# A change to a kernel

A Trainium2 kernel in Tile. Each change is traced through the code before it is run; then its result is given, and at the end why.

## The inputs

From the reference program:

~~~python
D_MODEL = 1024
BATCH = 1
SEQ = 256
DEPTH = 2
GRID_W = 64
CTX_LEN = 256
Q_BLOCK = 128
ROPE_THETA = 10000.0
NORM_EPS = 1e-6
N_MOD = 6
GQA_HEADS = 8
GQA_KV_HEADS = 2
GQA_GROUP = GQA_HEADS // GQA_KV_HEADS
GQA_HEAD_DIM = 64
GQA_WIDTH = GQA_HEADS * GQA_HEAD_DIM
LRU_WIDTH = 512
LRU_BLOCKS = 8
LRU_BLOCK_W = LRU_WIDTH // LRU_BLOCKS
CONV_WIDTH = 4
CONV_PAD = (1, 2)
LRU_C = 8.0
MLA_HEADS = 8
MLA_NOPE = 64
MLA_ROPE = 32
MLA_V = 64
MLA_Q_LORA = 384
MLA_KV_LORA = 256
MLA_WIDTH = MLA_HEADS * MLA_V
N_BRANCHES = 3
IN_WIDTHS = (GQA_WIDTH, GQA_KV_HEADS * GQA_HEAD_DIM, GQA_KV_HEADS * GQA_HEAD_DIM, LRU_WIDTH, LRU_WIDTH,
             MLA_Q_LORA, MLA_KV_LORA, MLA_ROPE, N_BRANCHES * D_MODEL)
IN_WIDTH = sum(IN_WIDTHS)
N_EXPERTS = 16
N_GROUPS = 4
EXPERTS_PER_GROUP = N_EXPERTS // N_GROUPS
TOPK_GROUPS = 1
GROUP_SCORE_TOPK = 2
TOP_K = 2
EXPERT_FF = 512
ROUTED_SCALE = 1.0
kernel_name = 'hybrid_gqa_rglru_mla_moe_prefix'
~~~

The reference program's inputs, by name, type and shape:

~~~text
x: float32 [1, 256, 1024]
c: float32 [1, 1024]
ctx: float32 [1, 256, 1024]
c_ctx: float32 [1024]
w_mod: float32 [2, 1024, 6144]
b_mod: float32 [2, 6144]
norm_mix: float32 [2, 1024]
norm_ffn: float32 [2, 1024]
w_in: float32 [2, 1024, 5536]
gqa_q_norm: float32 [2, 64]
gqa_k_norm: float32 [2, 64]
conv_w: float32 [2, 4, 512]
conv_b: float32 [2, 512]
lru_w_a: float32 [2, 2, 8, 64, 64]
lru_b_a: float32 [2, 2, 512]
lru_w_i: float32 [2, 2, 8, 64, 64]
lru_b_i: float32 [2, 2, 512]
lru_lam: float32 [2, 2, 512]
mla_q_a_norm: float32 [2, 384]
mla_w_qb: float32 [2, 384, 768]
mla_kv_a_norm: float32 [2, 256]
mla_w_kvb: float32 [2, 256, 1024]
w_branch_attn: float32 [2, 512, 1024]
w_branch_lru: float32 [2, 512, 1024]
w_branch_mla: float32 [2, 512, 1024]
w_out: float32 [2, 1024, 1024]
router_w: float32 [1024, 16]
router_bias: float32 [16]
moe_w_gate: float32 [2, 16, 1024, 512]
moe_w_up: float32 [2, 16, 1024, 512]
moe_w_down: float32 [2, 16, 512, 1024]
final_norm: float32 [1024]
~~~

## The kernel

This version passes the check below. Parts that the changes do not touch are left out, as marked.

~~~python
import collections
import itertools
import math
from contextlib import ExitStack
import concourse.bass as bass
import concourse.tile as tile
from concourse import mybir
from concourse.bass import ds
F32 = mybir.dt.float32
F32R = mybir.dt.float32r
BF = mybir.dt.bfloat16
I32 = mybir.dt.int32
AF = mybir.ActivationFunctionType
OP = mybir.AluOpType
AX = mybir.AxisListType
PSUM = bass.MemoryType.PSUM
DRAM = bass.MemoryType.DRAM
D = 1024
KC = D // 128
NL = 2
EPS = 1e-6
NE = 16
# ... lines 23 to 25 left out
WG = 2048
SPLIT = 512
NS = 2
ND = NE - NS
DCAP = (192,) + (128,) * 4 + (64,) * 9
XB = (9, 7)
# ... lines 32 to 37 stand in the diff
XL = 9
XJ = 4
XR = XJ * NE * (XL + 4) + NE
FILL = ((0.5, 0.75, 0.5), (1.0, 1.75, 0.5))
_FIELDS = [
# ... lines 43 to 49 stand in the diff
    _OFF[_n] = (_o, _w)
    _o += _w
NCONST = _o
class Net:
    def __init__(self, tc, ins, out, ctx):
        self.tc, self.nc, self.I, self.out, self.ctx = tc, tc.nc, ins, out, ctx
        e = ctx.enter_context
        self.const = e(tc.tile_pool(name="const", bufs=1))
        self.small = e(tc.tile_pool(name="small", bufs=4))
        self.wp = e(tc.tile_pool(name="wp", bufs=4))
        self.ps = e(tc.tile_pool(name="ps", bufs=1, space=PSUM))
        self.dr = e(tc.tile_pool(name="dr", bufs=1, space=DRAM))
# ... lines 62 to 64 left out
        self.modAB, self.norms = {}, {}
        self.units, self.rate, self.credit = iter(()), 0, 0
        self.ready = collections.deque()
    def c(self, name):
        o, w = _OFF[name]
        return self.cp[:, o:o + w]
    def acc(self):
        return self.ps.tile([128, 512], F32, name="acc", bufs=4)
    def at(self):
        return self.ps.tile([128, 512], F32, name="at", bufs=2)
    def tp(self):
        return self.ps.tile([128, 512], F32, name="tp", bufs=2)
# ... lines 77 to 86 left out
    def copy(self, out, in_):
        self.flip ^= 1
        if self.flip:
            self.nc.scalar.copy(out, in_)
        else:
            self.nc.vector.tensor_copy(out, in_)
    def feed(self, rate, *units):
        self.drain()
        self.units, self.rate, self.credit = itertools.chain(*units), rate, 0.0
# ... lines 96 to 100 left out
    def drain(self):
        for _ in self.units:
            pass
    def mm3(self, acc, ah, al, bh, bl, start, stop):
        nc = self.nc
        nc.tensor.matmul(acc, ah, bh, start=start, stop=False)
        nc.tensor.matmul(acc, ah, bl, start=False, stop=False)
        nc.tensor.matmul(acc, al, bh, start=False, stop=stop)
# ... lines 109 to 118 left out
        h = self.sp.tile([128, SPLIT], F32R, name="wh")[:, :m * n].rearrange("p (m n) -> p m n", m=m)
# ... lines 120 to 126 left out
        for pair in ((2, 3), (0, 1)):
# ... lines 128 to 144 left out
    def proj_tok(self, ws, lh, ll, tiles, evac, first=0, pre=()):
# ... lines 146 to 175 left out
    def setup(self):
# ... lines 177 to 182 left out
        self.tri = const.tile([128, 128], BF, name="trib")
        nc.vector.tensor_copy(self.tri, self.c("tri"))
        self.ones = const.tile([128, 128], BF, name="onesb")
        nc.vector.memset(self.ones, 1.0)
        self.one = self.c("iota")[:, 1:2]
        self.rb = const.tile([128, NE], F32, name="rb")
        nc.vector.tensor_scalar(self.rb, self.c("rbias"), 0.5, None, op0=OP.add)
        self.toki = const.tile([128, 4, 2], BF, name="toki")
        for t in range(4):
            nc.vector.memset(self.toki[:, t, 0:1], 128.0 * t)
            nc.vector.tensor_copy(self.toki[:, t, 1:2], self.c("tok"))
# ... lines 194 to 199 stand in the diff
            x = T.tile([128, 16], F32, name="lx")
            z = T.tile([128, 16], F32, name="lz")
            z2 = T.tile([128, 16], F32, name="lz2")
            s = T.tile([128, 16], F32, name="lser")
            lam = self.c("lam")
            nc.vector.tensor_scalar(s, lam, -1.0, None, op0=OP.mult)
            nc.vector.tensor_tensor(z, lam, s, op=OP.max)
            nc.scalar.activation(x, z, AF.Exp, scale=-1.0)
# ... lines 208 to 222 left out
    def mod_steps(self, l, g):
# ... lines 224 to 226 left out
        ps = self.at() if (l, g) == (0, 1) else self.acc()
# ... lines 228 to 234 left out
        row = bias
# ... lines 236 to 246 left out
        if g:
            X = self.const.tile([128, 2, 8], F32, name=f"mod{l}{g}")
# ... lines 249 to 264 left out
    def mod_row(self, dst, l, g, j0, s):
        t = self.modd[l][g - 1]
        src = bass.AP(tensor=t.tensor, offset=t.offset + (32 * j0 + s) * 512, ap=[[0, 128], [32 * 512, 2], [1, 512]])
        self.nc.gpsimd.dma_start(dst.rearrange("p (j n) -> p j n", j=2), src)
    def norm_r(self, x, junk):
        ss = self.small.tile([128, 1], F32, name="ss")
        self.nc.scalar.activation(junk, x, AF.Square, accum_out=ss)
        return self.rstd(ss, 1, D)
# ... lines 273 to 276 left out
    def first_in(self, hp, hh, hl):
        nc = self.nc
        xT = hp.tile([128, 8, 512], F32, name="xT")
# ... lines 280 to 303 left out
        def mod(c):
            ps = self.tp()
# ... lines 306 to 309 left out
            row = hp.tile([128, 512], F32, name="row", bufs=2)
# ... lines 311 to 321 left out
        def parts(n, w, k, m):
            h = hp.tile([128, m, w.shape[2]], F32R, name=f"{n}h", bufs=2)
            lo = hp.tile([128, m, w.shape[2]], F32R, name=f"{n}l", bufs=2)
            nc.scalar.copy(h, w[:, k:k + m])
            nc.vector.tensor_sub(lo, w[:, k:k + m], h.bitcast(F32))
            return h, lo
# ... lines 328 to 381 left out
        dr = hp.tile([128, 128], F32, name="dr", bufs=2)
# ... lines 383 to 404 left out
        for pr, (ha, hb) in enumerate(pairs):
            pts = {h: pool.tile([128, 4, 256], F32, name="pt", bufs=2) for h in (ha, hb)}
# ... lines 407 to 601 left out
        t1 = T.tile([128, 4, 32], F32, name="rm")
# ... lines 603 to 700 left out
    def branch(self, l, b, o, T, th, m, mh=None, ml=None, ws=None):
# ... lines 702 to 726 left out
    def after_mix(self, l, XP, tiles, mh, ml, x, h2, ws, oh=None):
        nc = self.nc
        nt = len(tiles)
        rt = self.routing_tiles(XP, l, nt)
        rw = self.c("rw").rearrange("p (k e) -> p k e", e=NE)
        with self.pool("am", side="left" if l else "right") as T:
            G = {}
            xT = {1: T.tile([128, 8, 256], F32, name="xT")} if l else {}
            def rows(s):
                g1 = T.tile([128, D], F32, name="g1")
                self.mod_row(g1, l, 1, 0, s)
                for t in (2 * s, 2 * s + 1):
                    nc.scalar.dma_start(x[t], self.xsrc(l, t))
                if l == 0:
                    A2, B2 = (T.tile([128, D], F32, name=n) for n in ("A2", "B2"))
                    self.mod_row(B2, l, 1, 2, s)
                    self.mod_row(A2, l, 2, 0, s)
                At, Bt = self.modAB[l, 2], self.modAB[l, 1]
                wr = T.tile([128, 8, 32], F32, name="wr")
                wb = T.tile([128, 8, NE], F32, name="wb")
                cl = T.tile([128, NE], F32, name="cl", bufs=2)
                full = [128, 8, NE]
                nc.vector.memset(wr, 0.0)
                nc.vector.tensor_mul(wr[:, :, :NE], rw, At[:, s, :, None].to_broadcast(full))
                nc.vector.tensor_mul(wb, rw, Bt[:, s, :, None].to_broadcast(full))
                a = self.at()
                nc.tensor.matmul(a[:, :128], self.one.to_broadcast([128, 128]), wb.rearrange("p k e -> p (k e)"),
                                 start=True, stop=True)
                nc.vector.tensor_reduce(cl, a[:, :128].rearrange("p (k e) -> p e k", e=NE), axis=AX.X, op=OP.add)
                G[s] = (g1, wr, cl) + ((A2, B2) if l == 0 else ())
            ssq = {}
            def proj(s, n):
                cols = slice(n * 512, (n + 1) * 512)
                def put(t, a):
                    y = T.tile([128, 512], F32, name="ytmp", bufs=2)
                    nc.vector.scalar_tensor_tensor(y, a, 0.5, G[s][0][:, cols], op0=OP.mult, op1=OP.mult)
                    nc.vector.tensor_add(x[t][:, cols], x[t][:, cols], y)
                    if n == 0:
                        ssq[t] = self.small.tile([128, 2], F32, name="ssq")
                    nc.scalar.activation(y, x[t][:, cols], AF.Square, accum_out=ssq[t][:, n:n + 1])
                self.proj_tok(ws[n], mh, ml, (2 * s, 2 * s + 1), put, tiles[0])
            def flip(s, n):
                if s not in xT:
                    xT[s] = T.tile([128, 8, 256], F32, name="xT")
# ... lines 771 to 776 left out
            def route(s):
# ... lines 778 to 794 left out
                nc.vector.tensor_reduce(lg, tp[:, :256].rearrange("p (t j e) -> p t e j", t=2, j=4)[:, :, :NE, :],
                                        axis=AX.X, op=OP.add)
# ... lines 797 to 818 left out
            if nt == 4:
# ... lines 820 to 830 left out
                self.ranks(T, rt, 0)
# ... lines 832 to 835 left out
                next(rt["pick"])
                self.ranks(T, rt, 2)
                mark(2)
            else:
                rows(1)
# ... lines 841 to 845 left out
                self.ranks(T, rt, 0)
        return rt
    def routing_tiles(self, pool, l, nt):
        r = {}
        r["r"] = pool.tile([128, nt], F32, name="rr")
        for n, w, dt in (("oh1", NE, F32), ("oh2", NE, F32), ("rk", NE, F32), ("rm", NE, F32), ("asg", NE, BF),
                         ("w1", 1, F32), ("w2", 1, F32)):
            r[n] = pool.tile([128, nt, w], dt, name="r" + n)
# ... lines 854 to 861 stand in the diff
        r["ctl"] = pool.tile([1, 1 + XL], I32, name="rctl")
        return r
    def choose(self, T, rt, lg, i0):
        nc = self.nc
        V = nc.vector
        t2 = slice(i0, i0 + 2)
        def tl(name, *shape):
            return T.tile([128, 2] + list(shape), F32, name="c" + name)
        sc, sel, th = tl("sc", NE), tl("sel", NE), tl("th", NE)
        nc.scalar.activation(th, lg, AF.Tanh, scale=0.5)
        V.scalar_tensor_tensor(sel, th, 0.5, self.rb[:, None, :].to_broadcast([128, 2, NE]), op0=OP.mult, op1=OP.add)
        ps, m1 = T.tile([128, 8, 6], F32, name="cps"), tl("m1", 4)
        s4 = sel.rearrange("p t (g e) -> p (t g) e", g=4)
        V.tensor_add(ps[:, :, 0:3], s4[:, :, 0:3], s4[:, :, 1:4])
        V.tensor_add(ps[:, :, 3:5], s4[:, :, 0:2], s4[:, :, 2:4])
        V.tensor_add(ps[:, :, 5:6], s4[:, :, 0:1], s4[:, :, 3:4])
        V.tensor_reduce(m1.rearrange("p t g -> p (t g)"), ps, axis=AX.X, op=OP.max)
        V.tensor_scalar(sc, th, 0.5, 0.5, op0=OP.mult, op1=OP.add)
        def first_max(src, n):
# ... lines 881 to 883 left out
            V.tensor_reduce(mx, src, axis=AX.X, op=OP.max)
            for i in range(2):
                V.scalar_tensor_tensor(cd[:, i, :n], src[:, i], mx[:, i:i + 1], self.c("adj")[:, NE - n:], op0=OP.is_ge,
                                       op1=OP.mult)
            V.tensor_reduce(fm, cd[:, :, :n], axis=AX.X, op=OP.max)
            return cd, fm
        def put(dst, cd, fm, n, op, f):
            for i in range(2):
                V.tensor_scalar(dst[:, i], cd[:, i, :n], fm[:, i:i + 1], f, op0=op, op1=OP.mult)
# ... lines 893 to 905 left out
        pr, w1, w2, tot = tl("pr", NE), tl("w1", 1), tl("w2", 1), tl("tot", 1)
        V.tensor_mul(pr, o1, sc)
        V.tensor_reduce(w1, pr, axis=AX.X, op=OP.add)
        V.tensor_mul(pr, o2, sc)
        V.tensor_reduce(w2, pr, axis=AX.X, op=OP.add)
        V.tensor_add(tot, w1, w2)
        V.reciprocal(tot, tot)
        V.tensor_mul(rt["w1"][:, t2], w1, tot)
        V.tensor_mul(rt["w2"][:, t2], w2, tot)
        if "idx" not in rt:
            V.tensor_mul(rt["we"], o1, rt["w1"].to_broadcast([128, 2, NE]))
            V.tensor_mul(pr, o2, rt["w2"].to_broadcast([128, 2, NE]))
            V.tensor_add(rt["we"], rt["we"], pr)
    def ranks(self, T, rt, i0):
        nc = self.nc
        V = nc.vector
        ps = self.at()
        for i in (i0, i0 + 1):
            o = ps[:, (i - i0) * NE:(i - i0 + 1) * NE]
            for j in range(i):
                nc.tensor.matmul(o, self.ones, rt["asg"][:, j], start=j == 0, stop=False)
            nc.tensor.matmul(o, self.tri, rt["asg"][:, i], start=i == 0, stop=True)
        t2 = slice(i0, i0 + 2)
        p3 = ps[:, :2 * NE].rearrange("p (t e) -> p t e", e=NE)
        V.scalar_tensor_tensor(rt["rm"][:, t2], p3, 1.0, rt["asg"][:, t2], op0=OP.add, op1=OP.mult)
        V.tensor_copy(rt["rk"][:, t2], p3)
    def tokens(self, oh, out, src):
        for t in range(4):
# ... lines 934 to 950 stand in the diff
            p = slice(i * 128 // n, (i + 1) * 128 // n)
            V.tensor_reduce(ws[p], ps[p, 5 * i + 2:5 * i + 5], axis=AX.X, op=OP.add)
    def extras(self, l, rt, cn, cap, big):
        nc = self.nc
        V = nc.vector
# ... lines 956 to 958 left out
        fg, on, po1, wv = (big[:, o + i * nb:o + (i + 1) * nb] for i in range(4))
# ... lines 960 to 966 left out
        V.tensor_tensor_scan(po1, on, fl1, 0.0, op0=OP.mult, op1=OP.add)
        p2 = big[:, :XL * nb].rearrange("p (i n) -> p i n", i=XL)
        ls = rt["ls"]
        for k in range(2):
            if k == 0:
                V.tensor_mul(wv, fl1, self.c("xe"))
# ... lines 973 to 976 left out
            for i in range(XL):
                V.scalar_tensor_tensor(p2[:, i], po1, float(i + 1), wv, op0=OP.is_equal, op1=OP.mult)
            V.tensor_reduce(ls[:, 1 + XL * k:1 + XL * (k + 1)], p2, axis=AX.X, op=OP.add)
        V.tensor_copy(ls[:, 0:1], po1[:, nb - 1:nb])
        V.tensor_copy(rt["ctl"], ls[0:1, :1 + XL])
    def counts(self, T, rt, nt):
        nc = self.nc
        ct = self.at()
        for i in range(nt):
            nc.tensor.matmul(ct[:, :NE], self.ones, rt["asg"][:, i], start=i == 0, stop=i == nt - 1)
# ... lines 987 to 993 left out
        self.extras(1, rt, cn, cap, big)
    def slots(self, T, P, rt):
        nc = self.nc
        V = nc.vector
        nt = 4
# ... lines 999 to 1010 stand in the diff
            oh = P.tile([128, nt * 128], BF, name="xoh", bufs=2).rearrange("p (t n s) -> p t n s", t=nt, n=n)
            V.tensor_tensor(oh, pl[:, None, None, :128 // n].to_broadcast(f4), src[:, :, :, None].to_broadcast(f4),
                            op=OP.is_equal)
            return oh.rearrange("p t n s -> p t (n s)")
        cn = self.counts(T, rt, nt)
        ps = self.at()[:, :2]
        self.tokens(marked(P, rt["rm"][:, :, 1:2]), ps, self.toki)
        ids = P.tile([128, 1], F32, name="ids")
        V.tensor_reduce(ids, ps, axis=AX.X, op=OP.add)
        V.tensor_copy(rt["idx1"], ids)
        yield
        ky = T.tile([128, NE], F32, name="xky")
        cm = T.tile([128, ND, ND], F32, name="xcm")
        pm = T.tile([128, ND, ND], F32, name="xpm")
        rk = T.tile([128, ND], F32, name="xrk")
        full = [128, ND, ND]
        V.scalar_tensor_tensor(ky, cn, float(NE), self.c("adj"), op0=OP.mult, op1=OP.add)
        kd = ky[:, NS:]
        V.tensor_tensor(cm, kd[:, None, :].to_broadcast(full), kd[:, :, None].to_broadcast(full), op=OP.is_gt)
        V.tensor_reduce(rk, cm, axis=AX.X, op=OP.add)
        V.tensor_tensor(pm, rk[:, :, None].to_broadcast(full), self.c("iota")[:, None, :ND].to_broadcast(full),
                        op=OP.is_equal)
        pt = pm.rearrange("p e q -> p q e")
        V.tensor_tensor(cm, pt, self.c("iota")[:, None, NS:].to_broadcast(full), op=OP.mult)
        V.tensor_reduce(rk, cm, axis=AX.X, op=OP.add)
        V.tensor_copy(rt["perm"], rk[0:1])
        P, big = yield
        rp = T.tile([128, nt, ND], F32, name="xrp")
        r2 = T.tile([128, nt, 2], F32, name="xr2")
        c4 = big[:, :nt * ND * ND].rearrange("p (t a b) -> p t a b", t=nt, a=ND)
        V.tensor_tensor(c4, pt[:, None].to_broadcast([128, nt, ND, ND]),
                        rt["rm"][:, :, None, NS:].to_broadcast([128, nt, ND, ND]), op=OP.mult)
        V.tensor_reduce(rp, c4, axis=AX.X, op=OP.add)
        V.tensor_scalar(r2[:, :, 0:1], rp[:, :, 0:1], -128.0, None, op0=OP.add)
        V.tensor_copy(r2[:, :, 1:2], rp[:, :, 11:12])
        we, pr = rt["we"], P.tile([128, nt, NE], F32, name="spr")
# ... lines 1047 to 1059 stand in the diff
        for bs in LISTED:
            listed(P, bs, ranks)
            P = yield
        T = P
        cap = T.tile([128, NE], F32, name="xcap")
        V.memset(cap[:, :NS], 128.0)
# ... lines 1066 to 1071 stand in the diff
        self.wi += 1
        return p.tile([128, WG], F32, name="w")
    def wload(self, src, k):
# ... lines 1075 to 1083 stand in the diff
        nc = self.nc
        nt = cols[0][0].shape[1]
        oh = T.tile([128, nt, 128], F32, name=name, bufs=1)
        pl = self.c("place")
        for t in range(nt):
            for i, (c, s) in enumerate(cols):
                n = s.stop - s.start
                if wt is None:
# ... lines 1092 to 1095 left out
    def pick(self, h2, oh, bank):
        nc = self.nc
        nt = len(h2)
        for k0 in (0, 4):
            tp = bank()
            for k in range(4):
                for t in range(nt):
                    nc.tensor.matmul(tp[:, k * 128:(k + 1) * 128], h2[t][:, (k0 + k) * 128:(k0 + k + 1) * 128],
                                     oh[:, t], start=t == 0, stop=t == nt - 1)
# ... lines 1105 to 1117 left out
    def full_x(self, T):
# ... lines 1119 to 1121 left out
        def put(k0, t3):
            nc.scalar.copy(xh[:, k0:k0 + 4], t3)
            nc.vector.tensor_sub(xl[:, k0:k0 + 4], t3, xh[:, k0:k0 + 4].bitcast(F32))
        return xh, xl, put
    def full_gather(self, T, T2, idx, *name):
        return self.full_turned(T, self.gather(T2, idx, 128, *name))
    def full_turned(self, T, xg):
        nc = self.nc
        xh, xl, put = self.full_x(T)
# ... lines 1131 to 1136 left out
    def full_in(self, T, x, ws, acc):
        nc = self.nc
        xh, xl = x
        ga, ua = acc(), acc()
        for a, w2 in ((ga, ws[0]), (ua, ws[1])):
            for k in range(8):
                h, lo = self.split(w2[k // 4][:, k % 4:k % 4 + 1])
                self.mm3(a, xh[:, k], xl[:, k], h[:, 0], lo[:, 0], k == 0, k == 7)
                self.fill()
        act = T.tile([128, 512], F32, name="act")
        nc.scalar.activation(act, ga, AF.Silu)
        nc.vector.tensor_mul(act, act, ua)
        return act
    def down(self, T, act, wd, acc):
# ... lines 1151 to 1159 left out
        ya = [acc(), acc()]
# ... lines 1161 to 1165 left out
    def half_gather(self, T, idx):
        nc = self.nc
        xg = self.gather(T, idx, 128)
        xT = T.tile([128, 8, 128], F32, name="xT", bufs=1)
# ... lines 1170 to 1175 left out
    def half_in(self, T, xT, ws, acc, mid=None):
# ... lines 1177 to 1196 left out
    def outputs(self, aT, wd, acc):
        ya = [acc(), acc()]
# ... lines 1199 to 1205 left out
    def places(self, T, cols, wt):
# ... lines 1207 to 1212 left out
        ot = T.tile([128, n, 128], F32R, name="ot", bufs=1)
# ... lines 1214 to 1222 left out
    def weighted(self, yh, yl, ya, w):
        nc = self.nc
        for n in range(2):
            nc.scalar.activation(yh[:, n], ya[n], AF.Copy, scale=w)
            nc.vector.scalar_tensor_tensor(yl[:, n], ya[n], w, yh[:, n].bitcast(F32), op0=OP.mult, op1=OP.subtract)
    def spread(self, ot, tok):
        self.nc.vector.tensor_tensor(ot, self.c("place")[:, None].to_broadcast([128, 4, 128]),
                                     tok[:, :, None].to_broadcast([128, 4, 128]), op=OP.is_equal)
        return ot
    def scatter(self, T, yh, yl, tok, put, ot=None):
        nc = self.nc
        ours = ot is None
        if ours:
            ot = self.spread(T.tile([128, 4, 128], F32R, name="ot", bufs=1), tok)
        for t in (2, 3, 0, 1):
            for n in range(2):
                a = self.at() if ours else self.acc()
                nc.tensor.matmul(a, ot[:, t], yh[:, n], start=True, stop=False)
                nc.tensor.matmul(a, ot[:, t], yl[:, n], start=False, stop=True)
                put(t, n, a)
                yield
    NAMES = ("moeg", "moeu", "moed")
    def expert_loads(self, l, wq):
# ... lines 1246 to 1250 left out
        else:
            order = [(m, e) for e in range(NS) for m in self.NAMES]
        return (self.wload(self.I[m][l, e, h], 2 if m in dn else 4) for m, e in order for h in range(2))
    def early(self, n):
        for _ in range(n):
            self.loaded.append(next(self.granules))
    def loads(self, n):
        return [self.loaded.popleft() if self.loaded else next(self.granules) for _ in range(n)]
# ... lines 1259 to 1261 left out
    def moe0(self, rt, x, h2, hs, wa):
        nc = self.nc
        eng = [mybir.EngineType.SP]
        with ExitStack() as st:
            e = st.enter_context
            w2, T = e(self.pool("w2", N0[1])), e(self.pool("moe", 2))
            self.wq += [w2] * N0[1]
            S = e(self.pool("sl"))
            P = hs.enter_context(self.pool("pk", side="right"))
            slots = self.slots(S, P, rt)
# ... lines 1272 to 1280 stand in the diff
                nc.vector.tensor_mul(z, a, g2[t // 2][:, c])
                (nc.vector if n else nc.gpsimd).tensor_tensor(x[t][:, c], x[t][:, c], z, op=OP.add)
            def put2(t, n, a):
# ... lines 1284 to 1301 stand in the diff
            xh, xl, place = self.full_x(T)
            next(slots)
            for k0, t3 in rt["pick"]:
                place(k0, t3)
            next(slots)
# ... lines 1307 to 1312 stand in the diff
            ya = self.down(T, act, ws[4:], self.acc)
# ... lines 1314 to 1320 stand in the diff
            out()
            ws = self.loads(6)
            act = self.full_in(T, (xh, xl), (ws[:2], ws[2:4]), self.acc)
            out(full(act, ws[4:], 10))
            for _ in range(2):
                slots.send(P)
            pk.close()
            pairs, parts = {}, {}
# ... lines 1329 to 1331 left out
            def half(act, b, i):
                def run():
                    if b not in parts:
                        parts[b] = T2.tile([128, 4, 128], F32, name="aT", bufs=1), []
                    aT, w = parts[b]
                    self.turned(aT, act, i)
                    w.append(i)
                    return self.outputs(aT, [downs[q][0] for q in MADE[b]], self.acc) if len(w) == 2 else None
                return run
            for p in ORDER:
# ... lines 1342 to 1345 left out
                ws = self.expert_at(0, ex, self.NAMES[:2])
                first = p in HALF and HALF[p][0] not in pairs
                if first:
                    ex0 = p, ex
                else:
                    for q, v in ([ex0] if p in HALF else []) + [(p, ex)]:
                        downs[q] = self.expert_at(0, v, self.NAMES[2:])
                new = []
                if p < 5:
                    act = self.full_in(T, self.full_gather(T, T2, rt["idx"][:, p:p + 1]), ws, self.acc)
                    new.append(full(act, downs[p][0], p))
                if p in HALF:
                    b, i = HALF[p]
                    if first:
                        pairs[b] = self.half_gather(T2, rt["idx"][:, b:b + 1])
# ... lines 1361 to 1375 stand in the diff
            fl = self.small.tile([128, 2], F32, name="ssq")
            gate = T.tile([128, 2, 512], F32, name="yh", bufs=1)
            g3 = [g.rearrange("p (n c) -> p n c", n=2) for g in g2]
            nc.vector.tensor_copy(fl[:, 0:1], rt["idx"][:, b:b + 1])
            nc.vector.tensor_scalar(fl[:, 1:2], fl[:, 0:1], 256.0, None, op0=OP.is_ge)
# ... lines 1381 to 1390 stand in the diff
            X = e(self.pool("ex"))
            ctl = rt["ctl"]
            cnt = self.counter(T2)
            self.wi, self.wq = 0, [w2] * N0[1] + [wa] * 5
            n = nc.values_load(ctl[0:1, 0:1], min_val=0, max_val=XB[0])
            with self.tc.For_i(0, n, 1) as i:
                ex = nc.values_load(ctl[0:1, ds(i + 1, 1)], engines=eng, min_val=0, max_val=NE - 1)
                wx = self.expert_at(0, ex)
                rc, wc = self.extra(X, rt, cnt, rt["we"])
                fs = [128, 4, 128]
                oh = X.tile(fs, BF, name="xoh")
                tw = X.tile([128, 4, 5], BF, name="xtw")
                ix, ws, tok = X.tile([128, 1], I32, name="ix"), X.tile([128, 1], F32, name="xw"), X.tile([128, 4], F32, name="xt")
                nc.vector.tensor_tensor(oh, self.c("place")[:, None].to_broadcast(fs), rc.to_broadcast(fs), op=OP.is_equal)
                nc.vector.tensor_copy(tw[..., :2], self.toki)
                self.parts(X, wc.rearrange("p t o -> p (t o)"), tw[..., 2:])
# ... lines 1407 to 1413 stand in the diff
                self.drain()
            self.feed(0, self.scatter(T, *last, None, put2, ot))
            self.drain()
    def counter(self, T):
        cnt = T.tile([128, 1], F32, name="cnt", bufs=1)
        self.nc.vector.memset(cnt, 0.0)
        return cnt
    def extra(self, T, rt, cnt, *weights):
        V = self.nc.vector
        ls = rt["ls"]
        nt = rt["rm"].shape[1]
        V.tensor_scalar(cnt, cnt, 1.0, None, op0=OP.add)
# ... lines 1426 to 1428 left out
        q2 = T.tile([128, nt, NE], F32, name="q2", bufs=1)
        V.tensor_scalar(s1, self.c("xi"), cnt, None, op0=OP.is_equal)
        for k in range(2):
            V.tensor_mul(s2, s1, ls[:, 1 + XL * k:1 + XL * (k + 1)])
            V.tensor_reduce(ev[:, k:k + 1], s2, axis=AX.X, op=OP.add)
        V.tensor_scalar(eo, self.c("iota"), ev[:, 0:1], None, op0=OP.is_equal)
        out = []
        for i, src in enumerate((rt["rm"],) + weights):
# ... lines 1437 to 1441 left out
    def moe1(self, rt, x):
        nc = self.nc
        V = nc.vector
        self.spx.close()
        At, Bt = self.modAB[1, 2], self.modAB[1, 1]
        with ExitStack() as st:
            e = st.enter_context
            w2, T = e(self.pool("w2", NW[2])), e(self.pool("moe", 2))
            self.wq += [w2] * NW[2]
            g2 = T.tile([128, D], F32, name="g2", bufs=1)
            self.mod_row(g2, 1, 2, 2, 1)
            def inputs(cols):
                xT = T.tile([128, 8, 128], F32, name="xT", bufs=1)
                def put(k0, t3):
                    for i in range(4):
                        k = k0 + i
                        a, b = At[:, 1, k:k + 1], Bt[:, 1, k:k + 1]
                        if i % 2:
                            nc.scalar.activation(xT[:, k], t3[:, i], AF.Identity, scale=a, bias=b)
                        else:
                            V.tensor_scalar(xT[:, k], t3[:, i], a, b, op0=OP.mult, op1=OP.add)
# ... lines 1463 to 1466 left out
            def gated(ya, w, m):
                yh, yl = (T.tile([128, 2, 512], F32R, name=f"y{p}", bufs=1) for p in "hl")
                for n in range(2):
                    c = slice(n * 512, (n + 1) * 512)
                    yo = T.tile([128, 512], F32, name="act")
# ... lines 1472 to 1489 left out
            for p in range(NE // 2):
                xT = nxt
# ... lines 1492 to 1494 left out
                self.drain()
                put = self.places(T, columns(p), rt["we"][:, :, 2 * p:2 * p + 2])
                act = self.half_in(T, xT[:, :, 64:], (g[4:6], g[6:]), self.at, lambda: self.turned(aT, act, 0))
                dn = self.loads(4)
                if p == 0:
                    res = [[self.acc(), self.acc()] for _ in x]
# ... lines 1501 to 1505 left out
                else:
                    fn = self.wtile()
# ... lines 1508 to 1515 left out
                ot, w = put
                if p == 0:
                    self.slots1(T, rt, T.tile([128, D], F32, name="yl", bufs=1))
                y = gated(self.outputs(aT, (dn[:2], dn[2:]), self.at), w, 128)
                self.feed(0.25, add(y, ot, 128, p == NE // 2 - 1))
            self.drain()
# ... lines 1522 to 1524 left out
            with self.tc.For_i(0, n, 1) as i:
                ex = nc.values_load(ctl[0:1, ds(i + 1, 1)], engines=[mybir.EngineType.SP], min_val=0, max_val=NE - 1)
                ws = self.expert_at(1, ex)
# ... lines 1528 to 1531 left out
                ot, w = self.places(T, cols, wc)
                self.feed(0, add(gated(self.outputs(aT, [ws[2]], self.at), w, 64), ot, 64, True))
                self.drain()
            for t in range(2):
                y = T.tile([128, D], F32, name=("yh", "yl")[t], bufs=1)
# ... lines 1537 to 1553 left out
    def pool(self, name, bufs=1, **kw):
        return self.tc.tile_pool(name=name, bufs=bufs, reuse_waits="tile", **kw)
    def layer(self, l, first, mix, hh, hl, pre, finish):
        nc = self.nc
        need_ctx = l == 0
        tiles = list(range(4)) if need_ctx else [2, 3]
# ... lines 1560 to 1566 left out
        MM = mg.enter_context(self.pool("mm"))
# ... lines 1568 to 1580 left out
        def pair(pool, b):
            return tuple(pool.tile([128, 4, n], F32R, name=f"o{p}{b}") for p in "hl")
        with self.pool("o0") as O0:
# ... lines 1584 to 1606 left out
            if l == 0:
                self.units = rest[0]
                self.drain()
# ... lines 1610 to 1621 left out
        self.drain()
        right.close()
        if l:
            mh, ml = hh[:, :, n:], hl[:, :, n:]
            XP, w2 = (right.enter_context(self.pool(*a, side="right")) for a in (("xp",), ("w2a", NW[1])))
            self.wq += [w2] * NW[1] + [self.wp] * 4
            wb = [self.load(self.I["wb"][l, 2, i], 16) for i in range(2)]
            ws = [self.wout(l, 0)]
            self.early(4)
        else:
            mh, ml, wb = hh, hl, None
            g2 = [MM.tile([128, 4, n], F32, name=f"o{p}1") for p in "hl"]
            ths[2] = [g2[dt // 4][:, dt % 4] for dt in range(8)]
            XP, w2 = (right.enter_context(self.pool(*a, side="right")) for a in (("xp",), ("w2a", N0[0])))
# ... lines 1636 to 1639 left out
        self.drain()
# ... lines 1641 to 1643 left out
        else:
            ws = [self.wout(l, n) for n in range(2)]
# ... lines 1646 to 1703 left out
def pack(np, i):
# ... lines 1705 to 1708 left out
    fld = {}
# ... lines 1710 to 1713 left out
    def rows(a):
        return np.broadcast_to(np.asarray(a, f32).reshape(1, -1), (128, np.size(a)))
    fld["ident"] = np.eye(128, dtype=f32)
    fld["tri"] = np.triu(np.ones((128, 128), f32), 1)
    fld["cs"] = np.stack([g["c_ctx"].reshape(8, 128), g["c"].reshape(8, 128)], -1).transpose(1, 0, 2).reshape(128, 16)
    fld["gmix"] = chan(g["norm_mix"], (2,))
    fld["convw"] = np.moveaxis(g["conv_w"].reshape(2, 4, 4, 128), 3, 0).transpose(0, 1, 3, 2).reshape(128, 32)
    fld["convb"] = chan(g["conv_b"], (2,))
    fld["ba"], fld["bi"], fld["lam"] = (chan(g[n], (2, 2)) for n in ("lru_b_a", "lru_b_i", "lru_lam"))
    fld["gcq"], fld["gckv"] = chan(g["mla_q_a_norm"], (2,)), chan(g["mla_kv_a_norm"], (2,))
    fld["bm"] = chan(g["b_mod"][0, :2048], ())
    for n, dim in (("g", 64), ("m", 32)):
        cos, sin = _rope(np, dim)
        for nm, t in (("cos", cos), ("sin", sin)):
            fld[nm + n] = t.reshape(2, 128, dim).transpose(1, 0, 2).reshape(128, 2 * dim)
# ... lines 1729 to 1731 left out
    gqk = np.broadcast_to(np.stack([q, swap(q), k, swap(k)], 1).reshape(2, 1, 256), (2, 128, 256))
    rope = np.broadcast_to(np.concatenate([fld.pop("cosg"), fld.pop("sing")], 1)[None], (2, 128, 256))
    out["gpack"] = A(np.concatenate([gqk, rope], 2).astype(f32))
    fld["iota"] = rows(np.arange(16))
    fld["place"] = rows(np.arange(1, 129))
    fld["rbias"] = rows(g["router_bias"])
    fld["fn"] = g["final_norm"].reshape(8, 128).T
    fld["tok"] = np.arange(128)[:, None].astype(f32)
    fld["rw"] = g["router_w"].reshape(8, 128, 16).transpose(1, 0, 2).reshape(128, 128)
# ... lines 1741 to 1746 stand in the diff
    out["x"], out["ctx"] = A(g["x"][0]), A(g["ctx"][0])
    out["nffn"] = A(np.broadcast_to(g["norm_ffn"].reshape(2, 2, 1, 512), (2, 2, 32, 512)).reshape(2, 64, 512))
    w = g["w_mod"].reshape(2, 8, 128, 3, 2048)
    out["wmod"] = A(w.transpose(0, 3, 1, 2, 4))
    w = w[0, :, :, 0].reshape(2, 4, 128, 2, 4, 256)
    out["wmod"][0, 0] = w.transpose(4, 0, 2, 1, 3, 5).reshape(8, 128, 2048)
    b = np.zeros((2, 3, 4, 32, 512), f32)
    b[:, :, :, 0:2] = g["b_mod"].reshape(2, 3, 4, 1, 512)
    out["bmod"] = b.reshape(2, 3, 128, 512)
    cuts = np.cumsum([512, 128, 128, 512, 512, 384, 256, 32])
    zq, zk, zv, zx, zy, zcq, zck, zkr, zg = np.split(g["w_in"], cuts, axis=2)
    def kp(a, h=1):
        l, kk, n = a.shape
        a = A(a.reshape(l, h, kk // 128 // h, 128, n).transpose(0, 1, 3, 2, 4)).reshape(l, h, 128, -1)
        return a if h > 1 else a[:, 0]
    def mkp(a):
        l, kk, n = a.shape
        a = a.reshape(l, kk // 128, 128, n // 256, 2, 128)
        return A(a.transpose(0, 3, 2, 4, 1, 5)).reshape(l, n // 256, 128, -1)
    out["wq"], out["wkv"] = kp(zq, 2), A(kp(np.concatenate([zk, zv], 2)))
    out["wck"], out["wcq"] = kp(np.concatenate([zck, zkr], 2), 2), kp(zcq, 2)
    out["wx"], out["wy"] = mkp(zx), mkp(zy)
# ... lines 1769 to 1795 left out
~~~

## The check

Each version is built for the chip and then run in the instruction-level simulator with its race detector on. The run must end, and the outputs must be finite and agree with the reference within bounds. A version can fail by a data race, a semaphore race, a deadlock, NaN or inf, wrong values, a read of memory that it has not written, or a refusal by the build. The simulator fills memory that was never written with NaN and refuses most reads of bytes that still belong to an earlier tile. Tile gives a tile its slot at its first write; tiles of one tag take their slots in the order in which the code first writes them, while other ready work may be reordered; a deadlock over slots is found when the kernel is built. The race detector takes semaphore waits and drains, with what follows from them, as order. Queue order serves between TensorE's matmuls and transposes, except in the row-tile case below; on another engine it does not order a compute instruction's write after an earlier compute instruction's read, whatever the distance. It also counts as data races, when nothing orders them, two engines on one PSUM bank and 32-partition quadrant, reads included; two matmuls from different row tiles of one tiling mode into one bank and quadrant; and two Pool instructions in which different Q7 cores both read or both write the same 16 partitions, the cores being counted from each operand's start partition. A wait on an engine's compute instruction covers its earlier compute instructions. Most reads of SBUF or PSUM bytes last written under another tensor's name are refused, padding included.

## Change 1, to the kernel above

~~~diff
--- before.py
+++ after.py
@@ -32,6 +32,11 @@
 ORDER = (5, 6, 1, 7, 8, 2, 11, 0, 9, 10, 3, 4, 12, 13)
 MADE = ((0,), (1,), (2,), (3,), (4,), (5, 6), (7, 8), (9, 10), (12, 13), (0, 11), (15,), (14,))
 HALF = {p: (b, i) for b in range(5, 10) for i, p in enumerate(MADE[b])}
+LAST = 8
+ROWS = {0: 0, 9: 128, 1: 256, 2: 384, 3: 512, 4: 640, 5: 768, 6: 896, 7: 1024, 10: 1152, 11: 1280}
+NROW = 1408
+PROW = [ROWS[p] if p < 5 else ROWS[HALF[p][0]] + 64 * HALF[p][1] if HALF[p][0] != LAST else 0 for p in range(ND)]
+PCAP = [0 if HALF.get(p, (0,))[0] == LAST else n for p, n in enumerate(DCAP)]
 LISTED = (11, 10, 5, 1), (6, 2, 9, 0), (7, 3, 4, 8)
 N0 = (5, 3)
 NW = (4, 6, 6)
@@ -43,7 +48,7 @@
     ("ident", 128), ("tri", 128), ("cs", 16), ("gmix", 16), ("convw", 32), ("convb", 8),
     ("ba", 16), ("bi", 16), ("lam", 16), ("gcq", 6), ("gckv", 4), ("bm", 16),
     ("cosm", 64), ("sinm", 64), ("iota", 16), ("place", 128), ("rbias", 16), ("tok", 1), ("rw", 128),
-    ("xe", 64), ("xi", 9), ("fn", 8), ("dcap", 14), ("toff", 4), ("adj", 16),
+    ("xe", 64), ("xi", 9), ("fn", 8), ("dcap", 14), ("toff", 4), ("adj", 16), ("prow", 14), ("pcap", 14),
 ]
 _OFF, _o = {}, 0
 for _n, _w in _FIELDS:
@@ -194,6 +199,7 @@
         self.modd = [[self.dr.tile([128, 512], F32, name=f"modd{l}{g}") for g in range(2)] for l in range(NL)]
         self.xd = self.dr.tile([512, D], F32, name="xd")
         self.h2d = self.dr.tile([512, D], F32, name="h2d")
+        self.yd = self.dr.tile([NROW + 1, D], F32, name="yd")
         self.hp4, self.hn4, self.hba, self.hbi = (const.tile([128, 16], F32, name=n)
                                                   for n in ("hp4", "hn4", "hba", "hbi"))
         with self.pool("setup", side="right") as T:
@@ -854,8 +860,9 @@
         if l == 0:
             r["idx"] = pool.tile([128, 12], I32, name="ridx")
             r["idx1"] = pool.tile([128, 1], I32, name="ridx1")
-            r["tok"] = pool.tile([128, 12, 4], F32, name="rtok")
-            r["ws"] = pool.tile([128, 12], F32, name="rws")
+            r["tok"] = pool.tile([128, 4], F32, name="rtok")
+            r["ws"] = pool.tile([128, 1], F32, name="rws")
+            r["row"] = pool.tile([128, 2, nt], I32, name="rrow")
             r["perm"] = pool.tile([1, ND], I32, name="rperm")
         r["we"] = pool.tile([128, nt, NE], F32, name="rwe")
         r["ls"] = pool.tile([128, 1 + 2 * XL], F32, name="rls")
@@ -934,17 +941,19 @@
             self.nc.tensor.matmul(out, oh[:, t], src[:, t], start=t == 0, stop=t == 3)
     def parts(self, T, w, out):
         V = self.nc.vector
-        f = T.tile(list(w.shape), F32, name="wf")
+        f = T.tile([int(x) for x in w.shape], F32, name="wf")
         V.tensor_copy(out[..., 0], w)
         V.tensor_sub(f, w, out[..., 0])
         V.tensor_copy(out[..., 1], f)
         V.tensor_sub(f, f, out[..., 1])
         V.tensor_copy(out[..., 2], f)
-    def found(self, T, ps, idx, tok, ws):
+    def found(self, T, ps, idx, tok=None, ws=None):
         V = self.nc.vector
         f = T.tile([128, 1], F32, name="fx")
         V.tensor_reduce(f, ps[:, :2], axis=AX.X, op=OP.add)
         V.tensor_copy(idx, f)
+        if tok is None:
+            return
         V.tensor_scalar(tok, self.c("toff"), f, None, op0=OP.add)
         n = ps.shape[1] // 5
         for i in range(n):
@@ -999,12 +1008,11 @@
         pl = self.c("place")
         def listed(P, bs, ranks):
             ps = self.at()
-            outs = [ps[:, 10 * i:10 * i + 5 * len(MADE[b])] for i, b in enumerate(bs)]
+            outs = [ps[:, 10 * i:10 * i + (10 if b == LAST else 2)] for i, b in enumerate(bs)]
             for b, o in zip(bs, outs):
-                ids = MADE[b]
-                self.tokens(marked(P, ranks(b)), o, tw[:, :, ids[0]:ids[-1] + 1:(ids[-1] - ids[0]) or 1])
+                self.tokens(marked(P, ranks(b)), o, tw if b == LAST else self.toki)
             for b, o in zip(bs, outs):
-                self.found(P, o, rt["idx"][:, b:b + 1], rt["tok"][:, b], rt["ws"][:, b:b + 1])
+                self.found(P, o, rt["idx"][:, b:b + 1], *((rt["tok"], rt["ws"]) if b == LAST else ()))
         def marked(P, src):
             n = src.shape[2]
             f4 = [128, nt, n, 128 // n]
@@ -1047,13 +1055,14 @@
         V.tensor_mul(we, rt["oh1"], rt["w1"].to_broadcast([128, nt, NE]))
         V.tensor_mul(pr, rt["oh2"], rt["w2"].to_broadcast([128, nt, NE]))
         V.tensor_add(we, we, pr)
-        V.tensor_tensor(c4, pt[:, None].to_broadcast([128, nt, ND, ND]),
-                        we[:, :, None, NS:].to_broadcast([128, nt, ND, ND]), op=OP.mult)
-        V.tensor_reduce(pr[:, :, :ND], c4, axis=AX.X, op=OP.add)
-        V.tensor_copy(pr[:, :, ND:], we[:, :, :NS])
-        tw = T.tile([128, nt, NE, 5], BF, name="stw")
-        V.tensor_copy(tw[..., :2], self.toki[:, :, None].to_broadcast([128, nt, NE, 2]))
-        self.parts(P, pr, tw[..., 2:])
+        lp = MADE[LAST]
+        c2 = c4[:, :, :2]
+        V.tensor_tensor(c2, pt[:, None, lp[0]:lp[1] + 1].to_broadcast([128, nt, 2, ND]),
+                        we[:, :, None, NS:].to_broadcast([128, nt, 2, ND]), op=OP.mult)
+        V.tensor_reduce(pr[:, :, :2], c2, axis=AX.X, op=OP.add)
+        tw = T.tile([128, nt, 2, 5], BF, name="stw")
+        V.tensor_copy(tw[..., :2], self.toki[:, :, None].to_broadcast([128, nt, 2, 2]))
+        self.parts(P, pr[:, :, :2], tw[..., 2:])
         def ranks(b):
             p = MADE[b][0]
             return r2 if b == 9 else rt["rm"][:, :, p - ND:p - ND + 1] if b > 9 else rp[:, :, p:p + len(MADE[b])]
@@ -1066,6 +1075,25 @@
         V.tensor_mul(cm, pm, self.c("dcap")[:, None, :].to_broadcast(full))
         V.tensor_reduce(cap[:, NS:], cm, axis=AX.X, op=OP.add)
         self.extras(0, rt, cn, cap, T.tile([128, XR], F32, name="xp2"))
+        base, most = (T.tile([128, NE], F32, name=n) for n in ("xrb", "xrc"))
+        for e in range(NS):
+            V.memset(base[:, e:e + 1], float(ROWS[11 - e]))
+        V.memset(most[:, :NS], 128.0)
+        for dst, name in ((base, "prow"), (most, "pcap")):
+            V.tensor_mul(cm, pm, self.c(name)[:, None, :].to_broadcast(full))
+            V.tensor_reduce(dst[:, NS:], cm, axis=AX.X, op=OP.add)
+        V.tensor_scalar(base, base, -1.0 - NROW, None, op0=OP.add)
+        fe = [128, nt, NE]
+        u, ok = (T.tile(fe, F32, name=n) for n in ("xu", "xok"))
+        V.tensor_tensor(u, rt["rm"], base[:, None, :].to_broadcast(fe), op=OP.add)
+        V.tensor_tensor(ok, rt["rm"], most[:, None, :].to_broadcast(fe), op=OP.is_le)
+        V.tensor_mul(u, u, ok)
+        fr = T.tile([128, 2, nt], F32, name="xfr")
+        for i, o in enumerate((rt["oh1"], rt["oh2"])):
+            V.tensor_mul(ok, u, o)
+            V.tensor_reduce(fr[:, i], ok, axis=AX.X, op=OP.add)
+        V.tensor_scalar(fr, fr, float(NROW), None, op0=OP.add)
+        V.tensor_copy(rt["row"], fr)
         yield
     def wtile(self):
         p = self.wq[self.wi % len(self.wq)]
@@ -1075,9 +1103,9 @@
         w = self.wtile()
         self.nc.sync.dma_start(w, src)
         return w.rearrange("p (k n) -> p k n", k=k)
-    def gather(self, T, idx, n, name="xg", bufs=None):
+    def gather(self, T, idx, n, name="xg", bufs=None, src=None):
         xg = T.tile([128, D], F32, name=name, bufs=bufs)
-        self.nc.gpsimd.indirect_dma_start(out=xg[:n], out_offset=None, in_=self.h2d,
+        self.nc.gpsimd.indirect_dma_start(out=xg[:n], out_offset=None, in_=self.h2d if src is None else src,
                                           in_offset=bass.IndirectOffsetOnAxis(ap=idx, axis=0))
         return xg
     def onehot(self, T, cols, name, wt=None):
@@ -1272,9 +1300,6 @@
             todo = []
             def pair(h, l):
                 return tuple(T.tile([128, 2, 512], F32R, name=n, bufs=b) for n, b in (h, l))
-            def put(t, n, a):
-                r = res[t][:, n * 512:(n + 1) * 512]
-                nc.vector.tensor_add(r, r, a)
             def put1(t, n, a):
                 c = slice(n * 512, (n + 1) * 512)
                 z = T.tile([128, 512], F32, name="act")
@@ -1284,18 +1309,16 @@
                 c = x[t][:, n * 512:(n + 1) * 512]
                 nc.vector.tensor_add(c, c, a)
                 if n:
-                    self.norms[t] = self.norm_r(x[t], T2.tile([128, D], F32, name=f"res{t}", bufs=1))
-            def put0(t, n, a):
-                nc.scalar.copy(res[t][:, n * 512:(n + 1) * 512], a)
+                    self.norms[t] = self.norm_r(x[t], T2.tile([128, D], F32, name="yg", bufs=4))
+            staged = itertools.cycle(("yh", "yl"))
             def out(*new):
                 for f, b in todo:
                     ya = f()
                     if b is not None:
-                        self.drain()
-                        y = pair(("yh", 1), ("yl", 1))
-                        self.weighted(*y, ya, rt["ws"][:, b:b + 1])
-                        self.feed(0.65, self.scatter(T, *y, rt["tok"][:, b], put0 if b == 11 else put))
-                        self.credit = -0.5
+                        y = T.tile([128, 2, 512], F32, name=next(staged), bufs=1)
+                        for n in range(2):
+                            nc.scalar.copy(y[:, n], ya[n])
+                        nc.scalar.dma_start(self.yd[ROWS[b]:ROWS[b] + 128], y.rearrange("p n c -> p (n c)"))
                 todo[:] = new
             def full(act, wd, b):
                 return lambda: self.down(T, act, wd, self.acc), b
@@ -1307,6 +1330,9 @@
             for t in (2, 3):
                 nc.gpsimd.dma_start(self.h2d[t * 128:(t + 1) * 128], h2[t])
             xg = self.gather(T, rt["idx1"], 128, "yh", 1)
+            zero = T.tile([128, D], F32, name="yl", bufs=1)
+            nc.vector.memset(zero[0:1], 0.0)
+            nc.gpsimd.dma_start(self.yd[NROW:NROW + 1], zero[0:1])
             ws = self.loads(6)
             act = self.full_in(T, (xh, xl), (ws[:2], ws[2:4]), self.acc)
             xh, xl = self.full_turned(T, xg)
@@ -1314,7 +1340,6 @@
             slots.send((P, T.tile([128, D], F32, name="yl", bufs=1)))
             hs.close()
             T2 = e(self.pool("moe2", 2))
-            res = [T2.tile([128, D], F32, name=f"res{t}", bufs=1) for t in range(4)]
             pk = ExitStack()
             P = pk.enter_context(self.pool("pk2"))
             out((lambda: ya, 11))
@@ -1361,15 +1386,15 @@
                     act = self.half_in(T, pairs[b][:, :, 64 * i:64 * i + 64], ws, self.acc)
                     new.append((half(act, b, i), None if first else b))
                 out(*new)
-            self.drain()
             g2 = [T2.tile([128, D], F32, name="xg") for _ in range(2)]
             for s in range(2):
                 self.mod_row(g2[s], 0, 2, 2, s)
-            for t in range(4):
-                for n in range(2):
-                    c = slice(n * 512, (n + 1) * 512)
-                    nc.vector.tensor_mul(res[t][:, c], res[t][:, c], g2[t // 2][:, c])
-                    nc.gpsimd.tensor_tensor(x[t][:, c], x[t][:, c], res[t][:, c], op=OP.add)
+            for t in (2, 3, 0, 1):
+                ys = [self.gather(T2, rt["row"][:, i, t:t + 1], 128, "yg", 4, self.yd) for i in range(2)]
+                nc.scalar.activation(ys[0], ys[0], AF.Copy, scale=rt["w1"][:, t])
+                nc.vector.scalar_tensor_tensor(ys[0], ys[1], rt["w2"][:, t], ys[0], op0=OP.mult, op1=OP.add)
+                nc.vector.tensor_mul(ys[0], ys[0], g2[t // 2])
+                nc.vector.tensor_add(x[t], x[t], ys[0])
             (f, b), = todo
             last = pair(("xh", 2), ("xl", 2))
             ya = f()
@@ -1381,10 +1406,10 @@
             nc.vector.tensor_scalar(fl[:, 0:1], fl[:, 0:1], 256.0, None, op0=OP.is_lt)
             nc.vector.tensor_scalar(gate, g3[0], fl[:, 0:1], None, op0=OP.mult)
             nc.vector.scalar_tensor_tensor(gate, g3[1], fl[:, 1:2], gate, op0=OP.mult, op1=OP.add)
-            ot = self.spread(T2.tile([128, 8, 128], F32R, name="xT", bufs=1)[:, :4], rt["tok"][:, b])
+            ot = self.spread(T2.tile([128, 8, 128], F32R, name="xT", bufs=1)[:, :4], rt["tok"])
             for n in range(2):
                 yo = T.tile([128, 512], F32, name="act")
-                nc.vector.scalar_tensor_tensor(yo, ya[n], rt["ws"][:, b:b + 1], gate[:, n], op0=OP.mult, op1=OP.mult)
+                nc.vector.scalar_tensor_tensor(yo, ya[n], rt["ws"], gate[:, n], op0=OP.mult, op1=OP.mult)
                 nc.scalar.copy(last[0][:, n], yo)
                 nc.vector.tensor_sub(last[1][:, n], yo, last[0][:, n].bitcast(F32))
             self.load_ahead(*((self.I["wq"][1, i], 4) for i in range(2)), (self.I["wkv"][1], 8))
@@ -1407,7 +1432,7 @@
                 ps = self.at()[:, :5]
                 self.tokens(oh, ps, tw)
                 self.found(X, ps, ix, tok, ws)
-                act = self.full_in(T, self.full_gather(T, T2, ix, "res0", 1), wx, self.acc)
+                act = self.full_in(T, self.full_gather(T, T2, ix, "yg", 4), wx, self.acc)
                 y = pair(("yh", 1), ("yl", 1))
                 self.weighted(*y, self.down(T, act, wx[2], self.acc), ws)
                 self.feed(0, self.scatter(T, *y, tok, put1))
@@ -1741,6 +1766,7 @@
     fld["xe"] = rows(np.tile(np.arange(16), XJ))
     fld["xi"] = rows(np.arange(1, XL + 1))
     fld["dcap"] = rows(np.array(DCAP))
+    fld["prow"], fld["pcap"] = rows(np.array(PROW)), rows(np.array(PCAP))
     fld["toff"] = rows(1 - 128 * np.arange(4))
     fld["adj"] = rows(np.arange(1, 17)[::-1])
     out["cpack"] = A(np.concatenate([fld[n].reshape(128, w) for n, w in _FIELDS], 1).astype(f32))
~~~

### Trace

1. The diff, in order.
   - Constants `LAST`, `ROWS`, `NROW`, `PROW`, `PCAP`, and fields `prow` and `pcap` (14 columns each) at the end of `_FIELDS`.
   - DRAM tile `yd`, [1409, 1024].
   - Routing tiles: `tok` shrinks to [128, 4], `ws` to [128, 1]; `row` is added as [128, 2, nt] I32.
   - `parts` casts its shape; `found` may stop after `idx`; `listed` uses `self.toki` except for block 8.
   - `tw` shrinks to two positions; `c2` is a part of `big`.
   - The last part of `slots` computes `rt["row"]` with small tiles `xrb`, `xrc`, `xu`, `xok`, `xfr`.
   - `gather` takes `src`.
   - `moe0`: `put`, `put0` and `res` go. `out` stages in tags `yh`/`yl` and stores to `yd`. A zero row is written. The combine gathers from `yd` into tag `yg` (4 slots).
   - The last block, the extras gather and `pack` follow suit.

2. Row map. `MADE` gives blocks 0 to 4 one position each, 5=(5,6), 6=(7,8), 7=(9,10), 8=(12,13), 9=(0,11), 10=(15), 11=(14). `ROWS` has 11 keys, every block but 8, so 11*128 = 1408 = `NROW`. `PROW`: p=0 gives 0, p=1..4 give 256, 384, 512, 640, p=5 gives 768, p=6 gives 832, p=10 gives 1024+64 = 1088, p=11 gives 128+64 = 192, p=12 and 13 give 0. The conditional parses as `A if p < 5 else (B if ... else 0)`, and `HALF[p]` exists for each p from 5 to 13. `PCAP` is 192, 128 four times, 64 for p=5..11, and 0 twice.

3. Does position 0, with 192 places over two blocks, stay consistent? Ranks 1..128 go to block 0, rows 0..127. Block 9 uses `r2`, whose first column is `rp - 128`, so rank 129 is place 1 of block 9, row `ROWS[9]` = 128. The formula gives 0+129-1 = 128. Rank 192 gives 191, and p=11 begins at 192. No overlap.

4. The two fixed experts. `ranks(b)` for b=11 has p=14 and reads `rm` column 0; b=10 reads column 1. `ROWS[11 - e]` gives 1280 for e=0 and 1152 for e=1, which match.

5. Row arithmetic. `rm` is (rank+1)*asg, so 1-based. `base` becomes start-1-1408, hence `u` = row-1408. `ok` is `rm <= most`; `u*ok*oh`, reduced, plus 1408 gives the row, or 1408 where the rank is over the cap or the expert lies in block 8. All are integers below 2^24, exact in the Vector engine's fp32. The largest row is 1408 and `yd` has 1409 rows, so nothing is out of bounds. `pm` is [e, q], and `prow` broadcast over q picks the value of the expert's position, as with `dcap`. `cm` is rewritten only after the `cap` reduce has used it; Tile tracks that.

6. Is any token counted twice or lost? Over the real cap: row 1408 (zero), and the loop over extras adds it through `put1`, with `cap` still from `dcap`. In block 8 within 64: `pcap` 0 gives the zero row, and the last scatter adds it with `rt["ws"]`. Else: one gather times `w1` or `w2`. `we` was oh1*w1+oh2*w2, so the weights agree. Each contribution comes once.

7. Shapes for `c2`. `c4` is [128,4,14,14], so `c4[:, :, :2]` is [128,4,2,14]. `pt[:, None, 12:14]` is [128,1,2,14], broadcast to the same. The reduce writes `pr[:, :, :2]`, [128,4,2]. `tw` is [128,4,2,5]; `self.parts` writes its columns 2..4 and the copy its first two. The matmul for block 8 streams [128,2,5] into 10 columns; the old slice for a pair had the same counts. The other blocks use `toki[:, t]`, 2 columns, into `ps[:, 10*i:10*i+2]`, as the `idx1` call does. Groups in this bank are opened and closed one after the other, and by the Trainium skill's PSUM page `first_mm` clears bits and not data, so finished columns stay.

8. `found` for block 8: `ps.shape[1] // 5` is 2, and partitions 0..63 read columns 2..4, 64..127 columns 7..9. For other blocks it returns after `idx`, before `ws` is touched. Readers of the removed columns: the final block has b=8 and reads `rt["tok"]` and `rt["ws"]` whole. The extras use their own `tok` and `ws`. Closed.

9. Who writes `yd` before the gathers? `out((lambda: ya, 11))` is queued and the next `out()` writes block 11. Block 10 is queued and written at the first `out(*new)` of the loop. In `ORDER`, p=6 completes block 5, p=8 block 6, p=10 block 7. p=11 is the first half of block 9, then p=0 queues both `full(...,0)` and (half, 9); p=9's `out` writes both. p=4's output is written by the `out` of p=12. The `out` of p=13 runs p=12's half with b `None` and leaves (half, 8), so `(f, b), = todo` unpacks one. All 1408 rows are written, and row 1408 by the gpsimd DMA from `zero[0:1]`, after a memset of exactly that partition. No NaN row is left.

10. DRAM ordering. Writes go from the Activation and Pool queues; reads are Pool indirect gathers. The Trainium skill's DMA page says that DMAs are ordered only by a wait on the full completion count. Here `yd` is a pool tile and the gather names `self.yd` whole, so Tile tracks a dependency on each of the 12 writes. `h2d` goes the same way, by slice writes and a whole-tile read. Unused places get idx 0 and hold finite values that no row index names.

11. Slots of `yh` and `yl` (one each). `yh`: `xg` for idx1, read by `full_turned`, then block 11's staging, which starts after. `yl`: `zero`, then `big`, then block 10. First writes follow code order: the zero memset, `c2`'s pass in `slots.send`, then a scalar copy. `big` is last used in that same send. Each staged tile is released by its store, which waits on nothing later. `gate` takes `yh` after the last store from it. No cycle.

12. Tag `yg` with 4 slots: each t takes two tiles, both dead after `tensor_add(x[t], ...)`. The third t waits for the first's Vector work, which needs only earlier things. The loop gather and the four `norm_r` scraps come afterwards. All callers give 4. `xg` has two slots: `g2` takes both after the last `half_gather`, whose tiles are already turned into `xT`.

13. Do removed drains leave work pending? Formerly each scatter was fed and drained; now those blocks feed nothing. `feed` itself starts with `self.drain()`, so leftovers finish there. PSUM: `ya` is two `acc` tiles, each read by a scalar copy and released; `at` has fewer users. Reuse stays tracked, so no bank collision follows.

14. Operands. `rt["w1"][:, t]` is [128,1], legal as an activation scale and as the Vector scalar. `rt["row"][:, i, t:t+1]` is [128,1] I32, like `idx[:, b:b+1]`. The store's `y.rearrange("p n c -> p (n c)")` is [128,1024] F32 to 128 rows of `yd`, no cast on the Activation queue. GpSimd touches no PSUM.

15. Timing of `rt["row"]`. It is written in the segment after the third `P = yield`, which also builds `ctl`. The printed lines show only two sends after the tuple; the send that reaches it lies in lines left out. `extras(0, ...)` already needed it, though its place before the combine is not printed. Were it after the combine, `row` would be unwritten there; lines 1329 to 1331 and 1342 to 1345 are the only gaps before the combine in which it can stand.

16. Space. Four `res` slots of 4096 bytes become four `yg` slots. `tw` falls from 640 to 80 bytes, `tok` and `ws` from 240 to 20; added are `row` 32, constants 112, and about 672 per slot in the pool sent last. Growth is small; the whole total cannot be formed.

17. Weighing. No fault was found in the row map, shapes, slots or orders. The riskiest access is the gather from `yd`, closed by step 9's full coverage and by `in_=self.h2d if src is None else src` on a tracked tile. What remains is the unprinted send and the exact space. A pass is expected.

Verdict before the run: it passes the check (chance of passing: 84 in 100).

### Result

The version passed the check. It also gave the right result on a Trainium2 chip.

## Why change 1 passed

A near version deadlocked:

~~~text
DeadlockException: Deadlock detected!
Tile xg_8355 (needed by I-8358, InstDMACopy from kernel.py::1108) is waiting for a slot of tag 'xg' (without tag= or offset=, a tile's tag is its name) of pool 'moe2' (bufs=2); all of that tag's slots are held by xg_8159, xg_8160.
Tile wh_8405 (needed by I-8407, InstTensorCopy from kernel.py::126) is waiting for a slot of tag 'wh' (without tag= or offset=, a tile's tag is its name) of pool 'split' (bufs=4); all of that tag's slots are held by wh_8377, wh_8384, wh_8391, wh_8398.
If the tiles on a line above must be live at the same time, raise bufs= for their tag or give some of them another tag.
  line 1818, in kernel: with tile.TileContext(nc) as tc:
~~~

From that version to this one:

~~~diff
--- before.py
+++ after.py
@@ -1433,5 +1433,5 @@
                 self.tokens(oh, ps, tw)
                 self.found(X, ps, ix, tok, ws)
-                act = self.full_in(T, self.full_gather(T, T2, ix), wx, self.acc)
+                act = self.full_in(T, self.full_gather(T, T2, ix, "yg", 4), wx, self.acc)
                 y = pair(("yh", 1), ("yl", 1))
                 self.weighted(*y, self.down(T, act, wx[2], self.acc), ws)
~~~

The place most easily broken is the gather inside `For_i`. `g2 = [T2.tile([128, D], F32, name="xg") for _ in range(2)]` fills both slots of tag `xg` in pool `moe2`. These tiles outlive the combine: `gate` is built from `g3`, and inside the loop `put1` does `nc.vector.tensor_mul(z, a, g2[t // 2][:, c])`.

The near version called `self.full_gather(T, T2, ix)`, whose default name is `xg`. Its message says that `xg_8355`, needed by the DMA I-8358, waits for a slot of `xg` with `bufs=2`, held by `xg_8159` and `xg_8160`. Those two are likely the `g2` pair. Their last readers are in the scatter of the same loop body, which needs the result of this very gather, so no slot comes free. The `wh` line is likely the consequence: four weight parts wait for matmuls whose `xh` comes from that gather.

`self.full_gather(T, T2, ix, "yg", 4)` takes a tag whose earlier tiles die at `nc.vector.tensor_add(x[t], x[t], ys[0])`. The kernel before the change was protected by another tag, `"res0", 1`, whose earlier tile `res[0]` was last read in the combine. The deciding rule, that a tile waits until a slot of its tag is free, comes from the message and the check's text.

The trace in hindsight. The forecast was right. Step 9 decided it: every row of `yd` is written before the gathers, and its order of blocks recounts correctly. Two details are wrong without touching the verdict. Step 11 gives the first write of `big` as the `c2` pass, but the printed `V.tensor_tensor(c4, ...)` that feeds `rp` writes it earlier in the same send, so the order of slots stands. Step 5 says that `prow` is broadcast over q, but `self.c(name)[:, None, :]` lies along q and is broadcast over e; the value picked is the one it states. Step 12 comes nearest to the real risk: it sees that `g2` takes both `xg` slots and that the loop gather uses `yg`. It does not ask how long `g2` lives, so the reads in `put1` and the need for another tag go unstated; step 17 names the `yd` gather as riskiest instead. Steps 15 and 16 rested on the left-out send and a total that could not be formed; the pass settles both for the simulator and the build. The right result on a chip was reported separately.

To carry over. When a change moves a gather inside a loop to another tag, list the tiles that hold that tag's slots and find their last readers; if all the slots are held and each holder has a reader that needs the gather's own result, that alone is enough for a deadlock, and a different tag for the gather or for a holder, or a spare slot, is a cure.
